# A change to a kernel

A Trainium2 kernel in raw Bass. Each change is traced through the code before it is run; then its result is given, and at the end why.

## The inputs

From the reference program:

~~~python
D_MODEL = 1024
BATCH = 1
SEQ = 1024
DEPTH = 2
DEC_BATCH = 1
DEC_SEQ = 64
PAST_LEN = 256
CHUNK = 64
MIX_W = D_MODEL
W_A = MIX_W // 2
W_B = MIX_W - W_A
HD_A = 64
N_HEADS_A = W_A // HD_A
N_KV_A = 2
N_IDX = 4
IDX_DIM = 64
MAX_TOPK = 256
HD_B = 128
N_HEADS_B = W_B // HD_B
Q_BLOCK = 128
ROPE_THETA = 10000.0
EPS = 1e-6
IDX_SCALE = (IDX_DIM ** -0.5) * (N_IDX ** -0.5)
IN_SIZES = (W_A, N_KV_A * HD_A, N_KV_A * HD_A, W_A,
            N_IDX * IDX_DIM, IDX_DIM, N_IDX,
            W_B, W_B, W_B, W_B)
IN_W = sum(IN_SIZES)
kernel_name = 'hymba_dsa_retention_stream_step'
_drawn_inputs = setup_inputs
def setup_inputs(seed: int = 0) -> dict:
    key = jax.random.key(seed)
    ks = jax.random.split(key, 16)
    f32 = jnp.float32
    D = D_MODEL
    return {
        'x_prompt': jax.random.normal(ks[0], (BATCH, SEQ, D), f32),
        'x_sample': jax.random.normal(ks[1], (DEC_BATCH, DEC_SEQ, D), f32),
        'cache_k_a': jax.random.normal(ks[2], (DEPTH, DEC_BATCH, PAST_LEN, N_KV_A, HD_A), f32),
        'cache_v_a': jax.random.normal(ks[3], (DEPTH, DEC_BATCH, PAST_LEN, N_KV_A, HD_A), f32),
        'cache_kidx_a': jax.random.normal(ks[4], (DEPTH, DEC_BATCH, PAST_LEN, IDX_DIM), f32),
        'state_s_b': 0.5 * jax.random.normal(ks[5], (DEPTH, DEC_BATCH, N_HEADS_B, HD_B, HD_B), f32),
        'c_prompt': jax.random.normal(ks[6], (BATCH, D), f32),
        'c_sample': jax.random.normal(ks[7], (DEC_BATCH, D), f32),
        'w_ada': 0.5 * (D ** -0.5) * jax.random.normal(ks[8], (DEPTH, D, 3 * D), f32),
        'b_ada': 0.02 * jax.random.normal(ks[9], (DEPTH, 3 * D), f32),
        'g_pre': 1.0 + 0.05 * jax.random.normal(ks[10], (DEPTH, D), f32),
        'w_in': (D ** -0.5) * jax.random.normal(ks[11], (DEPTH, D, IN_W), f32),
        'w_out': (MIX_W ** -0.5) * jax.random.normal(ks[12], (DEPTH, MIX_W, D), f32),
        'g_post': 1.0 + 0.05 * jax.random.normal(ks[13], (DEPTH, D), f32),
    }
def setup_inputs(seed=0):
    import zlib
    import numpy as np
    out = dict(_drawn_inputs(seed))
    spreads = {}
    factors = {}
    for name, (base, spread) in spreads.items():
        noise = np.random.default_rng([zlib.crc32(name.encode()), seed]).standard_normal(out[name].shape)
        drawn = base * np.exp(spread * noise) if base else spread * noise
        out[name] = __import__('jax').numpy.asarray(drawn.astype(out[name].dtype))
    for name, factor in factors.items():
        out[name] = (out[name] * factor).astype(out[name].dtype)
    return out
~~~

## The kernel

This version passes the check below. Parts that the changes do not touch are left out, as marked.

~~~python
from contextlib import ExitStack
from itertools import zip_longest
import numpy as np
import concourse.bass as bass
from concourse import mybir
ALU = mybir.AluOpType
ACT = mybir.ActivationFunctionType
F32 = mybir.dt.float32
F32R = mybir.dt.float32r
BF16 = mybir.dt.bfloat16
I32 = mybir.dt.int32
P = 128
D = 1024
KT = D // P
DEPTH = 2
SEQ = 1024
DEC = 64
PAST = 256
PT_ = SEQ // P
NT = PT_ + 1
SAMPLE = PT_
CHUNK = 64
HD = 64
# ... lines 24 to 26 left out
GROUP = 4
NHB = 4
# ... lines 29 to 40 left out
RET0, GATE, ATT0, OUT0, OUT1 = 1, 5, 6, 8, 9
SAMPLE_KEYS = SEQ
KEY_BLOCKS = PT_ + PAST // P + 1
# ... lines 44 to 46 left out
NS = len(SEARCHED)
COUNTS = 32 * NS
def step_of(l, c, t):
    return (l * NCH + c) * NT + t
def lct(g):
    return g // (NCH * NT), g // NT % NCH, g % NT
def kind(g):
    return KIND[lct(g)[1]] if 0 <= g < STEPS else None
# ... lines 55 to 57 left out
        if kind(g) in kinds:
# ... lines 59 to 61 left out
ROPE = ordinals(("idx", "ret", "att"))
RET = ordinals(("ret",))
ATT = ordinals(("att",))
GATES = ordinals(("gate",))
# ... lines 66 to 80 left out
def hidden_turns(i):
    out = []
    if i + 3 < NT:
        out.append((0, i + 3))
    if 0 <= i - 2 < STEPS and lct(i - 2)[1] == OUT1 and lct(i - 2)[0] + 1 < DEPTH:
        out.append((lct(i - 2)[0] + 1, lct(i - 2)[2]))
    return out
# ... lines 88 to 90 left out
def roots_first(i):
    if 0 <= i < STEPS and lct(i)[1] == OUT1:
        l, c, t = lct(i)
        return l, t, 0, 2 if t and l + 1 < DEPTH else 1
    if 0 < i < STEPS and lct(i - 1)[1] == OUT1 and lct(i - 1)[2] == SAMPLE:
        return lct(i - 1)[0], NT, 1, 2
    return None
# ... lines 98 to 111 left out
    return kind(i) in ("idx", "att") and lct(i)[2] == SAMPLE - 1
# ... lines 113 to 120 left out
def last_probs(n):
    g, h = head(n)
    return ("p", g, h, len(att_parts(g)) - 1)
def att_slot(i, q):
    j = i - 1
    if kind(j) == "att":
        n = GROUP * ATT[j] + q
        first = GROUP * (ATT[j] - ATT[j] % (NKV * NT))
        return (n,) + tuple(m if m >= first else None for m in (n - 2, n - 3))
    if kind(j - 1) == "att":
        n = GROUP * (ATT[j - 1] + 1) + q
        last = GROUP * (ATT[j - 1] + 1) - 1
        return (None,) + tuple(m if m <= last else None for m in (n - 2, n - 3))
    return None, None, None
# ... lines 135 to 145 stand in the diff
    return (C + 1) * KT + t if t < KT and C + 1 < DEPTH * NCH else None
def raw_items():
    out = [("w", s) for s in range(KT)]
    for g in range(STEPS):
        if weight_slice(g) is not None:
            out.append(("w", weight_slice(g)))
        out += [("ada", a) for a in ada_slices(g)]
    return out
RAW = raw_items()
RAW_AT = {item: n for n, item in enumerate(RAW)}
def plan_units():
    turns, logits = ["vec"], []
    turns += [("h", 0, t, u) for t in (0, 1) for u in (0, 1)]
    for i in range(-1, STEPS + 2):
        j = i - 1
        t = lct(j)[2]
        for q in range(QUARTERS):
# ... lines 163 to 166 left out
            n, turned, _ = att_slot(i, q)
# ... lines 168 to 180 left out
        for lt in hidden_turns(i):
# ... lines 182 to 185 left out
TURNS, LOGITS = plan_units()
TURN_AT = {key: n for n, key in enumerate(TURNS)}
LOGIT_AT = {key: n for n, key in enumerate(LOGITS)}
PROB_UNITS = {key: n for n, key in enumerate(k for k in TURNS if k[0] == "p")}
RB = 2
RAWS = 3
# ... lines 192 to 206 stand in the diff
class Ring:
    def __init__(self, banks, at, full, taken):
        self.banks, self.at, self.full, self.taken = banks, at, full, taken
# ... lines 210 to 221 left out
    def filled(self, ins, key):
        ins.then_inc(self.full[self.at[key] % RB], 1)
    def take(self, ins, key):
        ins.then_inc(self.taken[self.at[key] % RB], 1)
class Stores:
    def __init__(self, sem):
        self.sem, self.issued = sem, 0
# ... lines 229 to 234 left out
def build(nc, x_prompt, x_sample, cache_k_a, cache_v_a, cache_kidx_a, state_s_b, c_prompt, c_sample,
# ... lines 236 to 239 left out
    with ExitStack() as ctx:
        def sb(name, shape, dt=F32):
            return ctx.enter_context(nc.sbuf_tensor(name, shape, dt))
        def sem(name):
            return ctx.enter_context(nc.semaphore(name))
# ... lines 245 to 247 left out
        hT = sb("hT", [P, KT, NT * P])
# ... lines 249 to 252 left out
        w_raw = sb("w_raw", [P, RAWS, 512])
# ... lines 254 to 257 left out
        U = sb("U", [P, 6016])
        cos_b = sb("cos_b", [P, PT_, 64])
        sin_b = sb("sin_b", [P, PT_, 64])
        ident = sb("ident", [P, P])
        causal = sb("causal", [P, P])
        cols = sb("cols", [P, 4, NHB])
        rows = sb("rows", [P, 4, 384])
        turned = sb("turned", [P, 2, 640])
        by_cos = sb("by_cos", [P, 320])
# ... lines 267 to 270 left out
        silu_c = sb("silu_c", [P, 2 * KT])
# ... lines 272 to 302 left out
        values = U[:, 2048:2048 + 2 * KEY_BLOCKS * HD].rearrange("p (n b e) -> p n b e", n=2, e=HD)
# ... lines 304 to 307 left out
        xt = U[:, 0:2048].rearrange("p (s n) -> p s n", s=2)
        xn = U[:, 2048:4096].rearrange("p (s n) -> p s n", s=2)
        mixed = [score[:, 3584:4096], score[:, 4096:4608]]
# ... lines 311 to 316 stand in the diff
            return score[:, o:o + blocks_of(t)[1] * P]
        def mask(t):
            n = blocks_of(t)[1] * P // 2
            o = sum(blocks_of(u)[1] * P // 2 for u in range(t))
            return score[:, o:o + n].bitcast(BF16)
        def bank(name):
            return ctx.enter_context(nc.psum_tensor(name, [P, 512], F32))
        proj = [bank("proj0"), bank("proj1")]
# ... lines 325 to 335 stand in the diff
        cache_landed = sem("cache_landed")
        vcache_landed = sem("vcache_landed")
        state_landed = sem("state_landed")
# ... lines 339 to 344 left out
        w_hi_ready = sem("w_hi_ready")
        w_lo_ready = sem("w_lo_ready")
        h_hi_ready = sem("h_hi_ready")
# ... lines 348 to 353 stand in the diff
        turn_taken = [sem(f"turn_taken{n}") for n in range(RB)]
        turn_hi = sem("turn_hi")
        logit_full = [sem(f"logit_full{n}") for n in range(RB)]
# ... lines 357 to 360 left out
        pv_done = sem("pv_done")
# ... lines 362 to 366 left out
        x_new = sem("x_new")
        x_squared = sem("x_squared")
# ... lines 369 to 385 left out
        def x_ordinal(l, t):
            return (l + 1) * NT + t
# ... lines 388 to 397 left out
        def raw_value(n):
            return 16 * sum(2 if RAW[m][0] == "w" and KIND[RAW[m][1] // KT % NCH] == "att" else 1
                            for m in range(n % RAWS, n + 1, RAWS))
        block = ctx.enter_context(nc.Block())
        @block.sync
        def _(sp):
# ... lines 404 to 407 left out
            for src in [c_prompt, c_sample]:
                sp.dma_start(vec_rows[r:r + KT, :], src.rearrange("a (k p) -> (a k) p", p=P)).then_inc(tables_landed, 16)
# ... lines 410 to 425 left out
            def load_raw(n):
                what, s = RAW[n]
                if n >= RAWS:
                    before, b = RAW[n - RAWS]
# ... lines 430 to 436 stand in the diff
                    dma = sp.dma_start(dst, w_ada[l, k * P:(k + 1) * P, grp * 512:(grp + 1) * 512])
                else:
                    l, c, k = s // KT // NCH, s // KT % NCH, s % KT
                    src = w_in[l, k * P:(k + 1) * P, :]
                    if KIND[c] == "idx":
                        dma = sp.dma_start(dst[:, 0:324], src[:, Q_I:Q_B])
                    elif KIND[c] == "ret":
                        part = src[:, Q_B:G_END].rearrange("p (s h n) -> p s h n", s=4, h=NHB)
                        dma = sp.dma_start(dst.rearrange("p (s n) -> p s n", s=4), part[:, :, c - RET0, :])
                    elif KIND[c] == "gate":
                        dma = sp.dma_start(dst, src[:, G_A:Q_I])
                    elif KIND[c] == "att":
                        n_ = c - ATT0
                        sp.dma_start(dst[:, 0:256], src[:, 256 * n_:256 * (n_ + 1)]).then_inc(raw_landed[n % RAWS], 16)
                        kv = src[:, K_A:G_A].rearrange("p (s h n) -> p s h n", s=2, h=NKV)
                        dma = sp.dma_start(dst[:, 256:384].rearrange("p (s n) -> p s n", s=2), kv[:, :, n_, :])
                    else:
                        a = (c - OUT0) * 512
                        dma = sp.dma_start(dst, w_out[l, k * P:(k + 1) * P, a:a + 512])
# ... lines 456 to 470 stand in the diff
            ret_stores = Stores(ret_stored)
            state_stores = Stores(state_stored)
# ... lines 473 to 476 left out
            for i in range(-1, STEPS + 2):
                while raw < len(RAW) and i + 2 < STEPS and RAW[raw] in \
                        [("w", weight_slice(g)) for g in (i + 1, i + 2) if g < STEPS] + [("ada", a) for g in (i + 1, i + 2) if g < STEPS for a in ada_slices(g)]:
                    load_raw(raw)
                    raw += 1
                if 4 <= i + 5 < NT:
                    load_input(i + 5)
                if kind(i) in ("idx", "att"):
                    l, c, t = lct(i)
                    src = turned[:, ROPE[i] % 2, 512:512 + HD]
                    sp.wait_ge(rope_done, ROPE[i] + 1)
# ... lines 488 to 497 left out
                if kind(i + 1) in ("idx", "att") and lct(i + 1)[2] == 2:
                    l, c, t = lct(i + 1)
                    before = [k for k in range(i + 1) if has_cache_turn(k)]
                    if before:
                        turns.wait_full(sp, ("cache", before[-1]))
# ... lines 503 to 511 left out
                if kind(i + 1) == "ret" and lct(i + 1)[2] == 4:
                    l, c, _ = lct(i + 1)
                    if c > RET0:
                        sp.wait_ge(out_full, RET[i + 1] // NT * NT)
                        logits.wait_taken(sp, ("kv", step_of(l, c - 1, SAMPLE)))
                    else:
                        turns.wait_taken(sp, ("h", l, SAMPLE, 1))
                    sp.dma_start(state_in, state_s_b[l, 0, c - RET0]).then_inc(state_landed, 16)
# ... lines 520 to 526 left out
                if roots_ret(i - 1) is not None:
                    l, c, t = lct(j)
                    sp.wait_ge(ret_out, RET[j] // 3 + 1)
# ... lines 530 to 564 left out
                if kind(i) == "out" and lct(i)[1] == OUT1:
                    l, c, t = lct(i)
                    n = x_ordinal(l, t)
                    sp.wait_ge(x_new, l * NT + t + 1)
# ... lines 569 to 590 left out
        def _(pe):
            def ada(bank_, l, grp, k, src, a, first, col0):
                for q in range(4):
                    j = grp * 4 + q - col0
                    ins = nc.tensor.matmul(bank_[:, 2 * j:2 * j + 2], src[:, q * P:(q + 1) * P],
                                           silu_c[:, k:2 * KT:KT], start=(first and q == 0), stop=False,
                                           skip_group_check=True)
                ins.then_inc(ada_used, 1)
            def turn(key, pieces):
                turns.wait_free(pe, key)
                for n, piece in enumerate(pieces):
                    ins = nc.tensor.transpose(turns.bank(key)[:, n * P:(n + 1) * P], piece, ident[:])
                turns.filled(ins, key)
            def project(g, quarter):
# ... lines 605 to 611 left out
                for k in range(quarter * per, (quarter + 1) * per):
# ... lines 613 to 618 left out
                    ins = nc.tensor.matmul(out, h_lo[:, g % 2, k, :], hi, start=False, stop=(k == KT - 1))
                if quarter == QUARTERS - 1:
                    ins.then_inc(proj_done, 1)
# ... lines 622 to 638 left out
            def weigh_values(n):
                g, h = head(n)
                l, c, t = lct(g)
                first, nblk = blocks_of(t)
                if h == 0:
                    pe.wait_ge(out_taken, out_ordinal(g))
                if t == SAMPLE:
                    pe.wait_ge(vcache_landed, 16 * (l * NKV + c - ATT0 + 1))
                for p, (a, m) in enumerate(att_parts(g)):
                    turns.wait_taken(pe, ("p", g, h, p))
                    slot = PROB_UNITS[("p", g, h, p)] % PTS
                    for b in range(m // P):
                        kb = a // P + b
                        v = values[:, c - ATT0, first + kb, :]
                        ins = nc.tensor.matmul(out_bank[:, h * HD:(h + 1) * HD], probsT[:, slot, b * P:(b + 1) * P],
                                               v, start=(kb == 0), stop=(kb == nblk - 1))
                    ins.then_inc(pv_done, 1)
                    yield
            def middle(g, q):
# ... lines 658 to 663 left out
                if kind(g) == "idx" and t in SEARCHED:
                    for _ in dot_keys(g, q, t, valid_keys(t)):
                        pass
                if kind(g) == "ret" and q == 1:
                    turns.wait_taken(pe, ("q", g))
                    qk = qkT[:, RET[g] % 3, :]
# ... lines 670 to 673 left out
                    pe.wait_ge(k_dec_ready, RET[g] + 1)
                    logits.filled(nc.tensor.matmul(logits.bank(("kv", g))[:, 0:P], k_dec[:, RET[g] % 2, :],
                                                   rows[:, ROPE[g] % 4, 256:384], start=True, stop=True), ("kv", g))
# ... lines 677 to 683 stand in the diff
                    return
                l, c, t = lct(g)
                r = RET[g]
                pe.wait_ge(out_taken, out_ordinal(g))
                logits.wait_taken(pe, ("att", g))
                ins = nc.tensor.matmul(out_bank[:, 0:P], attm[:, r % 2, :], rows[:, ROPE[g] % 4, 256:384],
                                       start=True, stop=(t == 0))
                if t:
                    if t == SAMPLE:
                        pe.wait_ge(state_landed, 16 * (r // NT + 1))
                        before = state_in
                    else:
                        logits.wait_taken(pe, ("kv", g - 1))
                        before = state[:, r % 3, :]
                    ins = nc.tensor.matmul(out_bank[:, 0:P], qkT[:, r % 3, 0:P], before, start=False, stop=True)
                ins.then_inc(out_full, 1)
            pe.wait_ge(tables_landed, 16 * (7 + 3 * DEPTH))
            nv_rows = 2 * KT + DEPTH * 40
            turns.wait_free(pe, "vec")
            turns.filled(nc.tensor.transpose(turns.bank("vec")[:, 0:nv_rows], vec_rows[0:nv_rows, :],
                                             ident[0:nv_rows, 0:nv_rows]), "vec")
# ... lines 705 to 711 stand in the diff
                    src = xn[:, t % 2, :]
                    turn(("h", l, t, u), [src[:, (4 * u + b) * P:(4 * u + b + 1) * P] for b in range(4)])
            turn_hidden(0, 0)
            turn_hidden(0, 1)
            for i in range(-1, STEPS + 2):
# ... lines 717 to 722 stand in the diff
                    if q == TURN_QUARTER and kind(i) in ("idx", "ret", "att"):
                        pe.wait_ge(rope_done, ROPE[i] + 1)
                        src = turned[:, ROPE[i] % 2, :]
                        turn(("q", i), [src[:, b * P:(b + 1) * P] for b in range(2 if kind(i) == "ret" else 4)])
                        if kind(i) != "ret":
                            turn(("k", i), [src[:, 512:640]])
                    if q == TURN_QUARTER and has_cache_turn(i):
# ... lines 730 to 742 stand in the diff
                        pe.wait_ge(mixed_landed[u], 16 * (l * NT + t + 1))
                        turn(("mix", l, t, u), [mixed[u][:, b * P:(b + 1) * P] for b in range(4)])
                for l, t in hidden_turns(i):
                    turn_hidden(l, t)
                if gate_spread(i):
                    l, s = gate_spread(i)
                    pe.wait_ge(mods_ready, 2)
                    for u in (0, 1):
                        key = ("gg", l, s, u)
                        turns.wait_free(pe, key)
                        for b in range(4):
                            col = post_gate[:, l, 4 * u + b, s:s + 1].to_broadcast([P, P])
                            ins = nc.tensor.matmul(turns.bank(key)[:, b * P:(b + 1) * P], col, ident[:],
                                                   start=True, stop=True)
                        turns.filled(ins, key)
        @block.scalar
        def _(act):
# ... lines 760 to 764 left out
            def square(src, total, signal, value):
                if squared:
                    act.wait_ge(*squared[-1])
                nc.scalar.activation(spare[:], src, ACT.Square, scale=D ** -0.5, accum_out=total).then_inc(signal, 1)
                squared.append((signal, value))
            def split_weights(s):
# ... lines 771 to 773 left out
                act.wait_ge(raw_landed[n % RAWS], raw_value(n))
                if C >= 2:
                    act.wait_ge(proj_done, (C - 1) * NT)
                nc.scalar.activation(w_hi[:, s % WS, 0:w], w_raw[:, n % RAWS, 0:w], ACT.Copy).then_inc(w_hi_ready, 1)
            def split_hidden(g):
# ... lines 779 to 787 left out
                nc.scalar.activation(h_hi[:, g % 2, :, :], hT[:, :, t * P:(t + 1) * P], ACT.Copy).then_inc(h_hi_ready, 1)
            def take_projection(g):
# ... lines 790 to 792 left out
                if kind(g) in ("idx", "ret", "att"):
                    ro = ROPE[g]
                    if ro >= 4:
                        act.wait_ge(rope_done, ro - 3)
                        if ROPE_STEPS[ro - 4] in RET:
                            act.wait_ge(out_full, RET[ROPE_STEPS[ro - 4]] + 1)
                    dst = rows[:, ro % 4, :]
                if kind(g) == "idx":
                    nc.scalar.activation(dst[:, 0:324], src[:, 0:324], ACT.Copy).then_inc(proj_taken, 1)
                elif kind(g) == "ret":
# ... lines 803 to 808 left out
                    nc.scalar.activation(dst[:, 0:384], src[:, 0:384], ACT.Copy).then_inc(proj_taken, 1)
                elif kind(g) == "gate":
                    n = GATES[g]
                    before = sum(1 for k in GATES if k < g and lct(k)[2] % 2 == t % 2)
                    if before:
                        act.wait_ge(gate_stored[t % 2], 16 * before)
                    nc.scalar.activation(gate_a[:, t % 2, :], src[:], ACT.Silu).then_inc(proj_taken, 1)
                elif kind(g) == "att":
                    blk = t if t < SAMPLE else SAMPLE_BLOCK
                    nc.scalar.activation(values[:, c - ATT0, blk, :], src[:, 320:384], ACT.Copy)
                    nc.scalar.activation(dst[:, 0:320], src[:, 0:320], ACT.Copy).then_inc(proj_taken, 1)
                else:
                    half = c - OUT0
                    if half == 0:
                        dst = y0[:, t, :]
                        if t == 0:
                            act.wait_ge(neg_ready, (ATT[g - 3] + 1) * GROUP)
                    else:
                        dst = y1
                        if t:
                            act.wait_ge(x_new, l * NT + t)
                    nc.scalar.activation(dst, src[:], ACT.Copy)
                    square(src[:], squares[:, t, 0, half:half + 1], proj_taken, g + 1)
            def square_x(n):
                t = n % NT
                for u in (0, 1):
                    square(xt[:, n % 2, u * 512:(u + 1) * 512], squares[:, t + 1, 1, u:u + 1], x_squared, 2 * n + u + 1)
# ... lines 836 to 858 left out
            def take_cache(g):
# ... lines 860 to 864 left out
                nc.scalar.activation(keys_hi[:, SAMPLE_KEYS:SAMPLE_KEYS + PAST], turns.bank(("cache", g))[:, 0:PAST],
                                     ACT.Copy).then_inc(turn_hi, 1)
            def take_probs(n):
                g, h = head(n)
                for p, (a, m) in enumerate(att_parts(g)):
# ... lines 870 to 872 left out
                    if u >= PTS:
                        act.wait_ge(pv_done, u - PTS + 1)
                    turns.take(nc.scalar.activation(probsT[:, u % PTS, 0:m], turns.bank(key)[:, 0:m], ACT.Copy), key)
            def middle(g, q):
# ... lines 877 to 886 left out
                n, turned_head, _ = att_slot(g + 1, q)
# ... lines 888 to 895 left out
            def late(g):
                if kind(g) == "ret":
                    r = RET[g]
# ... lines 899 to 901 left out
                    nc.scalar.activation(o_raw[:, r % 6, :], out_bank[:, 0:P], ACT.Copy,
                                         scale=cols[:, 0, lct(g)[1] - RET0:lct(g)[1] - RET0 + 1]).then_inc(out_taken, 1)
            relu_count = [0]
            for t in (0, 1):
                act.wait_ge(x_landed[t % 2], 16)
# ... lines 907 to 912 stand in the diff
            split_hidden(0)
            for i in range(-1, STEPS + 2):
                if i + 2 < STEPS:
                    split_hidden(i + 2)
# ... lines 917 to 922 stand in the diff
                    middle(i - 1, q)
                    if q == TURN_QUARTER and kind(i) in ("idx", "ret", "att"):
                        take_turn(i)
                    if q == TURN_QUARTER and has_cache_turn(i):
# ... lines 927 to 936 stand in the diff
                    for u in (0, 1):
                        key = ("mix", l, t, u)
                        turns.wait_full(act, key)
                        turns.take(nc.scalar.activation(
                            hT[:, 4 * u:4 * u + 4, t * P:(t + 1) * P],
                            turns.bank(key)[:].rearrange("p (k n) -> p k n", k=4), ACT.Copy), key)
                if gate_spread(i):
                    l, s = gate_spread(i)
                    if s:
                        act.wait_ge(x_new, l * NT + SAMPLE)
# ... lines 947 to 960 left out
        def _(pool):
            def lower_weights(s):
                C = s // KT
                w = WIDTH[C % NCH]
                n = RAW_AT[("w", s)]
                pool.wait_ge(w_hi_ready, s + 1)
                nc.gpsimd.tensor_tensor(w_lo[:, s % WS, 0:w], w_raw[:, n % RAWS, 0:w],
                                        w_hi[:, s % WS, 0:w].bitcast(F32), ALU.subtract).then_inc(w_lo_ready, 1)
            def lower_hidden(g):
                t = lct(g)[2]
                pool.wait_ge(h_hi_ready, g + 1)
                nc.gpsimd.tensor_tensor(h_lo[:, g % 2, :, :], hT[:, :, t * P:(t + 1) * P],
                                        h_hi[:, g % 2, :, :].bitcast(F32), ALU.subtract).then_inc(h_lo_ready, 1)
            def times_sin(g):
                t = lct(g)[2]
                ro = ROPE[g]
                heads, half = (2, 64) if kind(g) == "ret" else (5, 32)
                w = heads * 2 * half
# ... lines 979 to 984 stand in the diff
                                        sn, ALU.mult).then_inc(sin_done, 1)
            roots = [0]
            def take_roots(lo, hi):
                n = roots[0]
                pool.wait_ge(means_ready, n + 1)
                nc.gpsimd.tensor_tensor(rstd[:, n % 2, lo:hi], means[:, n % 2, lo:hi],
                                        minus_half[:].to_broadcast([P, hi - lo]), ALU.pow).then_inc(rstd_ready, 1)
                roots[0] += 1
            def gate_retained(g):
                r = RET[g]
                a, b = r % 6 - 2, r % 9 - 2
                pool.wait_ge(ret_normed, r // 3 + 1)
                nc.gpsimd.tensor_tensor(o_raw[:, a:a + 3, :], o_raw[:, a:a + 3, :], gate_b[:, b:b + 3, :],
                                        ALU.mult).then_inc(ret_out, 1)
            nc.gpsimd.memset(minus_half[:], -0.5).then_inc(consts_set, 1)
            pool.wait_ge(consts_set, 1)
            for t in range(2):
                take_roots(1, 2)
            for s in range(KT):
                lower_weights(s)
            take_roots(1, 2)
# ... lines 1006 to 1017 stand in the diff
                    take_roots(0, 3)
                if roots_ret(i - 1) is not None:
                    gate_retained(roots_ret(i - 1))
                if kind(i + 1) in ("idx", "ret", "att"):
                    times_sin(i + 1)
        @block.vector
        def _(dve):
            done = [0]
            last = [None]
            def do(ins):
                ins.then_inc(dve_done, 1)
                done[0] += 1
                last[0] = (dve_done, done[0])
                return done[0]
            def signal(ins, sem_, value):
                ins.then_inc(sem_, 1)
# ... lines 1034 to 1038 left out
            def fence():
                if last[0] is not None:
                    dve.wait_ge(*last[0])
# ... lines 1042 to 1048 left out
            def mean_squares(t, lo, hi):
                q = squares[:, t, lo:hi, :]
                if hi == 2:
                    dve.wait_ge(x_squared, 2 * norms[0] + 2)
# ... lines 1053 to 1057 left out
            def rope(g):
                l, c, t = lct(g)
                ro = ROPE[g]
                heads, half = (2, 64) if kind(g) == "ret" else (5, 32)
                w = heads * 2 * half
                cs = cos_b[:, t if t < SAMPLE else PAST // P, 0:64:64 // half].unsqueeze(1).to_broadcast([P, 2 * heads, half])
                src = rows[:, ro % 4, 0:w].rearrange("p (h n) -> p h n", n=half)
# ... lines 1065 to 1073 stand in the diff
                    do(nc.vector.tensor_scalar(w_idx[:, t % 4, :], rows[:, ro % 4, 320:324], IDX_SCALE, None, ALU.mult))
                if ro >= 2:
                    turns.wait_full(dve, ("q" if ROPE_STEPS[ro - 2] in RET else "k", ROPE_STEPS[ro - 2]))
# ... lines 1077 to 1083 stand in the diff
                                      for x in (bc, bs) for k in (0, 1))
                    do(nc.vector.tensor_tensor(dst[:, :, :, 0, :], c0, s1, ALU.subtract))
                    signal(nc.vector.tensor_tensor(dst[:, :, :, 1, :], c1, s0, ALU.add), rope_done, ro + 1)
                    return
                dst = turned[:, ro % 2, 0:w].rearrange("p (h s n) -> p h s n", s=2, n=half)
                do(nc.vector.tensor_tensor(dst[:, :, 0, :], bc[:, :, 0, :], bs[:, :, 1, :], ALU.subtract))
                signal(nc.vector.tensor_tensor(dst[:, :, 1, :], bc[:, :, 1, :], bs[:, :, 0, :], ALU.add),
                       rope_done, ro + 1)
            def lower(key):
# ... lines 1093 to 1096 left out
                if key[0] == "cache":
                    at = slice(SAMPLE_KEYS, SAMPLE_KEYS + PAST)
                    take(turns, nc.vector.tensor_tensor(keys_lo[:, at], src[:, 0:PAST], keys_hi[:, at].bitcast(F32),
# ... lines 1100 to 1110 left out
            def weigh_relus(g, h):
# ... lines 1112 to 1115 left out
                for p, (a, m) in enumerate(parts):
# ... lines 1117 to 1119 left out
                    if h == 0:
                        fence()
                        ins = nc.vector.tensor_scalar(acc, src, w, None, ALU.mult)
                    else:
                        dve.wait_ge(relu_used, n + 1 - len(parts))
                        ins = nc.vector.scalar_tensor_tensor(acc, src, w, acc, ALU.mult, ALU.add)
# ... lines 1126 to 1132 left out
            def count_pass(n):
# ... lines 1134 to 1140 left out
                ins = nc.vector.tensor_scalar(found[:, n % 2, 0:valid_keys(t)], s,
# ... lines 1142 to 1177 left out
            def retain(g):
# ... lines 1179 to 1190 left out
                if t == 0:
                    ins = nc.vector.tensor_copy(state[:, (r + 1) % 3, :], kv)
                else:
                    if t == SAMPLE:
                        dve.wait_ge(state_landed, 16 * (r // NT + 1))
                        before, keep = state_in, gamma ** DEC
                    else:
                        logits.wait_taken(dve, ("kv", g - 1))
                        before, keep = state[:, r % 3, :], gamma ** P
# ... lines 1200 to 1205 left out
                    ins = nc.vector.scalar_tensor_tensor(after, before, keep, kv, ALU.mult, ALU.add)
# ... lines 1207 to 1219 left out
            def norm_retained(g):
                r = RET[g]
                dve.wait_ge(rstd_ready, ret_unit[0] + 1)
                for k in range(3):
                    s = r % 6 - 2 + k
                    ins = nc.vector.tensor_scalar(o_raw[:, s, :], o_raw[:, s, :], mean_var[:, s, 0:1],
# ... lines 1226 to 1228 left out
                signal(ins, ret_normed, r // 3 + 1)
            def row_maxima(g, h):
                l, c, t = lct(g)
                n = ATT[g] * GROUP + h
                if n >= 3:
                    turns.wait_full(dve, last_probs(n - 3))
                for p, (a, m) in enumerate(key_parts(blocks_of(t)[1] * P)):
                    key = ("l", g, h, p)
                    fence()
# ... lines 1238 to 1240 left out
                        row_max[:, n % 4, p - 1:p] if p else LOWEST, ALU.add, ALU.max, row_max[:, n % 4, p:p + 1]), key)
                fence()
                signal(nc.vector.tensor_scalar(neg_max[:, n % 4:n % 4 + 1], row_max[:, n % 4, p:p + 1], -ATT_SCALE,
# ... lines 1244 to 1254 stand in the diff
                signal(nc.vector.tensor_tensor(dst.rearrange("p (h e) -> p h e", e=HD),
                                               out_bank[:, 0:256].rearrange("p (h e) -> p h e", e=HD),
                                               inv_sum[:].unsqueeze(2).to_broadcast([P, GROUP, HD]), ALU.mult),
                       out_taken, out_ordinal(g) + 1)
                dve.wait_ge(gate_landed[n % 2], 16 * (n // 2 + 1))
                fence()
                signal(nc.vector.tensor_tensor(dst, dst, gate_in[:, n % 2, :], ALU.mult), att_ready, n + 1)
            def norm_x(l, t, unit):
# ... lines 1263 to 1268 left out
                signal(nc.vector.tensor_scalar(xn[:, t % 2, :], xt[:, n % 2, :], root(unit, 1), None, ALU.mult),
                       xn_ready, n + 1)
            def take_hidden(l, t):
                s = int(t == SAMPLE)
                if l:
                    dve.wait_ge(h_lo_ready, step_of(l - 1, OUT1, t) + 1)
                    dve.wait_ge(mods_ready, 2)
                else:
                    dve.wait_ge(mods_ready, 1)
                for u in (0, 1):
                    key = ("h", l, t, u)
                    turns.wait_full(dve, key)
                    for b in range(4):
                        k = 4 * u + b
                        ins = nc.vector.tensor_scalar(hT[:, k, t * P:(t + 1) * P], turns.bank(key)[:, b * P:(b + 1) * P],
                                                      pre_scale[:, l, k, s:s + 1], pre_shift[:, l, k, s:s + 1],
                                                      ALU.mult, ALU.add)
                        if b < 3:
                            do(ins)
                    take(turns, ins, key)
            def add_residual(l, t, unit):
                n = x_ordinal(l, t)
                s = int(t == SAMPLE)
                dve.wait_ge(proj_taken, step_of(l, OUT1, t) + 1)
# ... lines 1293 to 1303 left out
            def column(l, which):
                a = 2 * KT + 40 * l + (0, 24, 32)[which]
                return vec[:, a:a + (24, 8, 8)[which]].unsqueeze(2)
            def both(ap):
                return ap.to_broadcast([P, KT, 2])
            def modulate(l, src, a, what, dst):
                sums = src[:, 2 * a:2 * a + 2 * KT].rearrange("p (k s) -> p k s", s=2)
                return nc.vector.tensor_tensor(dst[:, l], sums, both(column(l, 0)[:, what * KT:(what + 1) * KT, :]), ALU.add)
# ... lines 1312 to 1314 left out
            dve.wait_ge(tables_landed, 16 * (7 + 3 * DEPTH))
            input_units = {}
            norms = [0]
            ret_unit = [0]
# ... lines 1319 to 1325 stand in the diff
            signal(nc.vector.scalar_tensor_tensor(pre_scale[:, 0], pre_scale[:, 0], 1.0, both(column(0, 1)),
                                                  ALU.add, ALU.mult), mods_ready, 1)
            take_hidden(0, 0)
            norm_x(0, 2, mean_squares(3, 1, 2))
            take_hidden(0, 1)
            for i in range(-1, STEPS + 2):
                if roots_first(i):
                    l, t, lo, hi = roots_first(i)
# ... lines 1334 to 1339 stand in the diff
                t = lct(j)[2]
                passes_here = list(search_range(lct(j)[0], j)) if kind(j) in ("ret", "gate") else []
                half = len(passes_here) // 2
                for q in range(QUARTERS):
                    if q == 0 and kind(i) in ("idx", "ret", "att"):
                        rope(i)
                    if q == 0 and roots_ret(i - 1) is not None:
                        norm_retained(roots_ret(i - 1))
                    if q == 0:
                        for n in passes_here[:half]:
# ... lines 1350 to 1352 left out
                    if kind(j) == "ret" and q == 1:
# ... lines 1354 to 1367 left out
                if kind(j) in ("ret", "gate"):
                    if final_tile(j) is not None:
                        if final_tile(j) == SEARCHED[0]:
                            dve.wait_ge(ret_stored, 16 * NHB * NT // 3 * (lct(j)[0] + 1))
                        finish_mask(final_tile(j))
                        if final_tile(j) == SEARCHED[0]:
                            for t in range(SEARCHED[0]):
                                do(nc.vector.memset(mask(t), 0.0))
                                fence()
                                do(nc.vector.memset(mask(t)[0:CHUNK, (t + 1) * P - CHUNK:(t + 1) * P], -BIG))
                if roots_first(i):
                    l, t, lo, hi = roots_first(i)
                    if hi == 2:
                        norm_x(l + 1, t - 1, unit)
# ... lines 1382 to 1392 stand in the diff
                    do(modulate(1, spare, 2 * KT, 1, pre_scale))
                    do(modulate(1, spare, 3 * KT, 2, post_gate))
                    fence()
                    do(nc.vector.scalar_tensor_tensor(pre_scale[:, 1], pre_scale[:, 1], 1.0, both(column(1, 1)),
                                                      ALU.add, ALU.mult))
                    do(nc.vector.tensor_tensor(post_gate[:, 0], post_gate[:, 0], both(column(0, 2)), ALU.mult))
                    signal(nc.vector.tensor_tensor(post_gate[:, 1], post_gate[:, 1], both(column(1, 2)), ALU.mult),
                           mods_ready, 2)
def rope_tables(half):
    inv = np.float32(10000.0) ** (-np.arange(half, dtype=np.float32) * np.float32(2.0) / np.float32(2 * half))
    ang = np.arange(SEQ, dtype=np.float32)[:, None] * inv.astype(np.float32)[None, :]
    return [np.ascontiguousarray(f(ang).astype(np.float32).reshape(PT_, P, half).transpose(1, 0, 2))
            for f in (np.cos, np.sin)]
def decay_columns():
    out = np.zeros((P, 4, NHB))
# ... lines 1408 to 1435 left out
~~~

## The check

Each version is built for the chip and then run in the instruction-level simulator with its race detector on. The run must end, and the outputs must be finite and agree with the reference within bounds. A version can fail by a data race, a semaphore race, a deadlock, NaN or inf, wrong values, a read of memory that it has not written, or a refusal by the build. The simulator fills memory that was never written with NaN and refuses most reads of bytes that still belong to an earlier tile. The race detector takes semaphore waits and drains, with what follows from them, as order. Queue order serves between TensorE's matmuls and transposes, except in the row-tile case below; on another engine it does not order a compute instruction's write after an earlier compute instruction's read, whatever the distance. It also counts as data races, when nothing orders them, two engines on one PSUM bank and 32-partition quadrant, reads included; two matmuls from different row tiles of one tiling mode into one bank and quadrant; and two Pool instructions in which different Q7 cores both read or both write the same 16 partitions, the cores being counted from each operand's start partition. A wait on an engine's compute instruction covers its earlier compute instructions. Most reads of SBUF or PSUM bytes last written under another tensor's name are refused, padding included.

## Change 1, to the kernel above

~~~diff
--- before.py
+++ after.py
@@ -135,11 +135,11 @@
 ADA_FIRST = [(0, grp, k) for k in range(KT) for grp in range(4)]
 ADA_LATER = [(0, grp, k) for k in range(KT) for grp in (4, 5)] + \
             [(l, grp, k) for l in range(1, DEPTH) for k in range(KT) for grp in range(6)]
-ADA_STEP0 = step_of(0, RET0, 0)
-ADA_PER_STEP = 2
+ADA_QUOTA = {step_of(0, RET0, 0) + n: 2 for n in range(NHB * NT)}
 def ada_slices(g):
-    a = (g - ADA_STEP0) * ADA_PER_STEP
-    return range(a, min(a + ADA_PER_STEP, len(ADA_LATER))) if g >= ADA_STEP0 and a < len(ADA_LATER) else range(0)
+    before = sum(n for k, n in ADA_QUOTA.items() if k < g)
+    return range(before, min(before + ADA_QUOTA.get(g, 0), len(ADA_LATER)))
+assert sum(ADA_QUOTA.values()) >= len(ADA_LATER)
 ADA_END = max(g for g in range(STEPS) if len(ada_slices(g)))
 def weight_slice(g):
     C, t = g // NT, g % NT
@@ -192,15 +192,15 @@
 WS = 2 * KT
 ADAS = 9
 PTS = 3
+QUOTAS = (6.3, 5.9)
 def search_range(l, g):
     _, c, t = lct(g)
-    quota = [5 + (t % 4 > 0) for _ in range(NHB) for t in range(NT)]
-    rest = COUNTS - sum(quota)
-    quota += [rest // 2, rest - rest // 2]
+    even = QUOTAS[l]
+    ends = [min(COUNTS, int((n + 1) * even)) if n <= NHB * NT else COUNTS for n in range((NHB + 1) * NT)]
     n = (c - RET0) * NT + t
-    if kind(g) not in ("ret", "gate") or n >= len(quota):
+    if kind(g) not in ("ret", "gate"):
         return range(0)
-    return range(sum(quota[:n]), sum(quota[:n + 1]))
+    return range(ends[n - 1] if n else 0, ends[n])
 def final_tile(g):
     _, c, t = lct(g)
     return SEARCHED[t - 2] if c == GATE and t >= 2 else None
@@ -311,6 +311,7 @@
         gate_row = U[:, 4096:5120]
         y1 = U[:, 5120:5632]
         y0 = score[:, 0:SCORE_COLS].rearrange("p (t n) -> p t n", t=NT)
+        ada_rows = hT[0:2, 4:8, 512:1024]
         ada_raw = score[:, 0:SCORE_COLS].rearrange("p (t n) -> p t n", t=ADAS)
         def scores(t):
             o = score_offset(t)
@@ -325,11 +326,13 @@
         spare = bank("spare")
         out_bank = bank("out_bank")
         logit_banks = [bank("logit0"), bank("logit1")]
+        ada_banks = proj + logit_banks
         turn_banks = [bank("turn0"), bank("turn1")]
         tables_landed = sem("tables_landed")
         raw_landed = [sem(f"raw_landed{n}") for n in range(RAWS)]
         ada_landed = [sem(f"ada_landed{n}") for n in range(ADAS)]
         ada_used = sem("ada_used")
+        ada_rows_ready = sem("ada_rows_ready")
         x_landed = [sem(f"x_landed{n}") for n in range(2)]
         mixed_landed = [sem(f"mixed_landed{n}") for n in range(2)]
         gate_landed = [sem(f"gate_landed{n}") for n in range(2)]
@@ -348,6 +351,7 @@
         h_lo_ready = sem("h_lo_ready")
         proj_done = sem("proj_done")
         proj_taken = sem("proj_taken")
+        cos_done = sem("cos_done")
         sin_done = sem("sin_done")
         rope_done = sem("rope_done")
         turn_full = [sem(f"turn_full{n}") for n in range(RB)]
@@ -430,7 +434,7 @@
                     if before == "w":
                         sp.wait_ge(w_lo_ready, b + 1)
                     else:
-                        sp.wait_ge(ada_used, len(ADA_FIRST) + b + 1)
+                        sp.wait_ge(ada_used, len(ADA_FIRST) + 1 + b + 1)
                 dst = w_raw[:, n % RAWS, :]
                 if what == "ada":
                     l, grp, k = ADA_LATER[s]
@@ -456,15 +460,16 @@
                 dma.then_inc(raw_landed[n % RAWS], 16)
             load_input(0)
             load_input(1)
+            raw = 0
             for a, (l, grp, k) in enumerate(ADA_FIRST):
                 if a >= ADAS:
                     sp.wait_ge(ada_used, a - ADAS + 1)
                 sp.dma_start(ada_raw[:, a % ADAS, :], w_ada[l, k * P:(k + 1) * P, grp * 512:(grp + 1) * 512])\
                   .then_inc(ada_landed[a % ADAS], 16)
-            raw = 0
-            while raw < KT:
-                load_raw(raw)
-                raw += 1
+                if a >= 5 and a % 2 and raw < KT:
+                    load_raw(raw)
+                    raw += 1
+            assert raw == KT
             load_input(2)
             load_input(3)
             value_stores = Stores(value_stored)
@@ -677,7 +682,9 @@
                 n, turned_head, weighed = att_slot(g + 1, q)
                 for _ in zip_longest(dot_keys(g, q, t, blocks_of(t)[1] * P) if n is not None else (),
                                      turn_probs(turned_head) if turned_head is not None else (),
-                                     weigh_values(weighed) if weighed is not None else ()):
+                                     ()):
+                    pass
+                for _ in weigh_values(weighed) if weighed is not None else ():
                     pass
             def late(g):
                 if kind(g) != "ret":
@@ -705,7 +712,15 @@
             turns.wait_taken(pe, "vec")
             for a, (l, grp, k) in enumerate(ADA_FIRST):
                 pe.wait_ge(ada_landed[a % ADAS], 16 * (a // ADAS + 1))
-                ada(out_bank, l, grp, k, ada_raw[:, a % ADAS, :], a, a == 0, 0)
+                nc.tensor.matmul(ada_banks[grp][0:2, :], silu_c[:, k:2 * KT:KT], ada_raw[:, a % ADAS, :],
+                                 start=(k == 0), stop=(k == KT - 1)).then_inc(ada_used, 1)
+            for grp in range(4):
+                pe.wait_ge(ada_rows_ready, grp + 1)
+                for q in range(4):
+                    j = 4 * grp + q
+                    ins = nc.tensor.transpose(out_bank[:, 2 * j:2 * j + 2], ada_rows[:, grp, q * P:(q + 1) * P],
+                                              ident[0:2, 0:2])
+            ins.then_inc(ada_used, 1)
             def turn_hidden(l, t):
                 pe.wait_ge(xn_ready, l * NT + t + 1)
                 for u in (0, 1):
@@ -717,6 +732,13 @@
                 for q in range(QUARTERS):
                     if i + 1 < STEPS:
                         project(i + 1, q)
+                    for a in ada_slices(i + 1)[q:q + 1]:
+                        l, grp, k = ADA_LATER[a]
+                        n = RAW_AT[("ada", a)]
+                        if a == 0:
+                            pe.wait_ge(x_squared, 2 * NT)
+                        pe.wait_ge(raw_landed[n % RAWS], raw_value(n))
+                        ada(spare, l, grp, k, w_raw[:, n % RAWS, :], a, a == 0, 16 if l == 0 else -8)
                     if q == 0:
                         late(i - 2)
                     middle(i - 1, q)
@@ -730,13 +752,6 @@
                         n = sum(1 for k in range(i + 1) if has_cache_turn(k))
                         pe.wait_ge(cache_landed, 32 * n)
                         turn(("cache", i), [cache_rows[:, b].rearrange("p s e -> p (s e)") for b in range(2)])
-                for a in ada_slices(i + 1):
-                    l, grp, k = ADA_LATER[a]
-                    n = RAW_AT[("ada", a)]
-                    if a == 0:
-                        pe.wait_ge(x_squared, 2 * NT)
-                    pe.wait_ge(raw_landed[n % RAWS], raw_value(n))
-                    ada(spare, l, grp, k, w_raw[:, n % RAWS, :], a, a == 0, 16 if l == 0 else -8)
                 if mixed_turn(i):
                     l, t = mixed_turn(i)
                     for u in (0, 1):
@@ -907,6 +922,9 @@
                 square_x(t)
             for s in range(KT):
                 split_weights(s)
+            for grp in range(4):
+                act.wait_ge(ada_used, len(ADA_FIRST) - 4 + grp + 1)
+                nc.scalar.activation(ada_rows[:, grp, :], ada_banks[grp][0:2, :], ACT.Copy).then_inc(ada_rows_ready, 1)
             for t in (2, 3):
                 act.wait_ge(x_landed[t % 2], 32)
                 square_x(t)
@@ -917,6 +935,10 @@
                 if i + 1 < STEPS:
                     if weight_slice(i + 1) is not None:
                         split_weights(weight_slice(i + 1))
+                if roots_first(i) and roots_first(i)[3] == 2:
+                    l, c, t = lct(i - 1)
+                    act.wait_ge(x_new, l * NT + t + 1)
+                    square_x(x_ordinal(l, t))
                 for q in range(QUARTERS):
                     if q == 0:
                         late(i - 2)
@@ -927,10 +949,6 @@
                         take_cache(i)
                 if i + 1 < STEPS:
                     take_projection(i + 1)
-                if kind(i) == "out" and lct(i)[1] == OUT1 and lct(i)[0] + 1 < DEPTH:
-                    l, c, t = lct(i)
-                    act.wait_ge(x_new, l * NT + t + 1)
-                    square_x(x_ordinal(l, t))
                 if mixed_turn(i):
                     l, t = mixed_turn(i)
                     act.wait_ge(h_lo_ready, step_of(l, OUT0 - 1, t) + 1)
@@ -979,6 +997,11 @@
                 pool.wait_ge(proj_taken, g + 1)
                 if ro:
                     pool.wait_ge(rope_done, ro)
+                if kind(g) == "ret":
+                    cs = cos_b[:, t if t < SAMPLE else PAST // P, :].unsqueeze(1).to_broadcast([P, 2 * heads, half])
+                    nc.gpsimd.tensor_tensor(by_cos[:, 0:w].rearrange("p (h n) -> p h n", n=half),
+                                            rows[:, ro % 4, 0:w].rearrange("p (h n) -> p h n", n=half), cs, ALU.mult)\
+                      .then_inc(cos_done, 1)
                 sn = sin_b[:, t if t < SAMPLE else PAST // P, 0:64:64 // half].unsqueeze(1).to_broadcast([P, 2 * heads, half])
                 nc.gpsimd.tensor_tensor(by_sin[:, 0:w].rearrange("p (h n) -> p h n", n=half),
                                         rows[:, ro % 4, 0:w].rearrange("p (h n) -> p h n", n=half),
@@ -1006,12 +1029,12 @@
             lower_hidden(0)
             pool.wait_ge(tables_landed, 16 * (7 + 3 * DEPTH))
             for i in range(-1, STEPS + 2):
-                if roots_first(i):
-                    take_roots(*roots_first(i)[2:])
                 if roots_input(i) is not None:
                     take_roots(1, 2)
                 if i + 2 < STEPS:
                     lower_hidden(i + 2)
+                if roots_first(i):
+                    take_roots(*roots_first(i)[2:])
                 if i + 1 < STEPS and weight_slice(i + 1) is not None:
                     lower_weights(weight_slice(i + 1))
                 if roots_ret(i) is not None:
@@ -1065,9 +1088,12 @@
                 bc = by_cos[:, 0:w].rearrange("p (h s n) -> p h s n", s=2, n=half)
                 bs = by_sin[:, 0:w].rearrange("p (h s n) -> p h s n", s=2, n=half)
                 dve.wait_ge(proj_taken, g + 1)
-                if ro:
-                    dve.wait_ge(rope_done, ro)
-                do(nc.vector.tensor_tensor(by_cos[:, 0:w].rearrange("p (h n) -> p h n", n=half), src, cs, ALU.mult))
+                if kind(g) == "ret":
+                    dve.wait_ge(cos_done, RET[g] + 1)
+                else:
+                    if ro:
+                        dve.wait_ge(rope_done, ro)
+                    do(nc.vector.tensor_tensor(by_cos[:, 0:w].rearrange("p (h n) -> p h n", n=half), src, cs, ALU.mult))
                 if kind(g) == "idx":
                     if HILO[g] >= 4 and relu_count[0]:
                         dve.wait_ge(relu_used, relu_count[0])
@@ -1077,7 +1103,8 @@
                     if keys_stored_before(g):
                         dve.wait_ge(key_stored[ro % 2], keys_stored_before(g))
                 dve.wait_ge(sin_done, ro + 1)
-                fence()
+                if kind(g) != "ret":
+                    fence()
                 if kind(g) != "ret":
                     dst = turned[:, ro % 2].rearrange("p (h c s n) -> p h c s n", c=2, s=2, n=half)
                     c0, c1, s0, s1 = (x[:, :, k, :].unsqueeze(2).to_broadcast([P, heads, 2, half])
@@ -1244,11 +1271,10 @@
                                                None, ALU.mult), neg_ready, n + 1)
             def finish_attention(g):
                 n = ATT[g]
-                dve.wait_ge(pv_done, PROB_UNITS[last_probs(n * GROUP + 3)] + 1)
                 dve.wait_ge(probs_ready, (n + 1) * GROUP)
-                fence()
                 do(nc.vector.reciprocal(inv_sum[:], row_sum[:, n % 2, :]))
                 fence()
+                dve.wait_ge(pv_done, PROB_UNITS[last_probs(n * GROUP + 3)] + 1)
                 if n >= 2:
                     dve.wait_ge(att_stored[n % 2], 16 * (n // 2))
                 dst = att_out[:, n % 2, :]
@@ -1319,7 +1345,7 @@
             for t in (0, 1):
                 norm_x(0, t, mean_squares(t + 1, 1, 2))
             turns.wait_taken(dve, "vec")
-            dve.wait_ge(ada_used, len(ADA_FIRST))
+            dve.wait_ge(ada_used, len(ADA_FIRST) + 1)
             do(modulate(0, out_bank, 0, 0, pre_shift))
             signal(modulate(0, out_bank, KT, 1, pre_scale), out_taken, 1)
             fence()
@@ -1334,6 +1360,9 @@
                     if lo == 0:
                         dve.wait_ge(proj_taken, i + 1)
                     unit = mean_squares(t, lo, hi)
+                for l, t in hidden_turns(i - 1):
+                    if l:
+                        take_hidden(l, t)
                 if roots_input(i) is not None:
                     unit = mean_squares(roots_input(i) + 1, 1, 2)
                 j = i - 1
@@ -1382,11 +1411,12 @@
                     if lo == 0:
                         add_residual(l, t, unit)
                 for l, t in hidden_turns(i):
-                    take_hidden(l, t)
+                    if l == 0:
+                        take_hidden(l, t)
                 if roots_input(i) is not None:
                     norm_x(0, roots_input(i), unit)
                 if i + 1 == ADA_END:
-                    dve.wait_ge(ada_used, len(ADA_FIRST) + len(ADA_LATER))
+                    dve.wait_ge(ada_used, len(ADA_FIRST) + 1 + len(ADA_LATER))
                     fence()
                     do(modulate(0, spare, 0, 2, post_gate))
                     do(modulate(1, spare, KT, 0, pre_shift))
~~~

### Trace

1. Hunks in order.
- `ADA_QUOTA` replaces the formula for `ada_slices`.
- `QUOTAS` reshapes `search_range`.
- `ada_rows` names `hT[0:2, 4:8, 512:1024]`; `ada_banks` names proj and logit banks; new semaphores `ada_rows_ready`, `cos_done`.
- SP: `ada_used` threshold +1; first eight `load_raw` interleaved with ADA_FIRST.
- PE: `weigh_values` runs after the zip; first modulation is row-wise with transposes into `out_bank`; later `ada` moves into the quarter loop.
- ACT: copies to `ada_rows`; `square_x` for layer 1 moves from the end of step i to the start of the next.
- Pool: cosine product for ret; `take_roots` moves behind `lower_hidden`.
- DVE: rope waits, `finish_attention` wait order, `ada_used` thresholds, layer-1 `take_hidden` moves to the top of the next step.

2. Do the ada ranges still match? ADA_LATER holds 16 + 48 = 64. Quotas cover steps 9 to 44, 72 in all. Step 9 gives range(0,2), step 40 gives range(62,64), step 41 gives range(64,64), and g below 9 gives range(0,0). ADA_END stays 40. Closed.

3. Search: layer 0 gives `int(6.3)=6`, then 12, up to `int(37*6.3)=233` at n = 36, capped by COUNTS, and COUNTS for later gate tiles. Ranges are contiguous from 0. The definitions of SEARCHED and `final_tile` tiles' timing are partly left out; at n = 37 all counts are complete and `final_tile` first needs t = 2, n = 38. Closed.

4. Start-up. The last matmuls are a = 28..31, for grp 0..3, raising `ada_used` to 29..32. ACT waits `32 - 4 + grp + 1` = 29..32, matching. Each group has its own bank, so `start=(k == 0)` clears nobody else. ACT writes `ada_rows`, [2,4,512] in fp32; PE waits `ada_rows_ready` 1..4 before transposing a [2,128] piece with `ident[0:2, 0:2]` into two columns of `out_bank`. DVE waits 33. The next writers of `hT` tiles 4 to 7 follow on DVE, behind that wait. PE itself waited for all four copies, so projections into those banks are ordered.

5. Can start-up lock? SP issues `load_raw(0..7)` at a = 5,7,...,19. `load_raw(3)` at a = 11 needs `w_lo_ready` 1, from Pool after two `take_roots`, fed by DVE's `mean_squares` for tiles 0 and 1, which stand before the `ada_used` wait. ACT's `split_weights` needs no ADA result. No cycle.

6. SP's raw ring: the third-last item, if ada b, needs `32 + 1 + b + 1`; ada b raises the semaphore to 33 + b + 1. Equal. PE's use at quarter 0 or 1 of step i needs loads that SP may issue in its step i-1. No cycle visible.

7. Cosine on Pool: `by_cos` is written after `rope_done >= ro`, which covers DVE's previous reads. DVE waits `cos_done` RET[g]+1, and `sin_done`. The two Pool products read `rows` and tables from the same start partition, so cores match. Non-ret steps write on DVE after `rope_done`. In `finish_attention` the `row_sum` producer is covered by `probs_ready`, and the fence after the reciprocal remains. Closed.

8. Now the three moves around OUT1. Write S_t for step OUT1, tile t, layer 0. DVE at the top of S_8: `roots_first` = (0,8,0,2), so `mean_squares` executes `dve.wait_ge(x_squared, 2 * norms[0] + 2)`. Nine input norms plus tiles 0..6 make norms 16, so the value is 34. ACT raises x_squared to 2n+u+1 with n = 16, u = 1, also 34: tile 7's second square. In the new code that square is issued at ACT's step S_8, since `roots_first(i)[3] == 2` and `lct(i - 1)` is tile 7.

9. What does ACT have to finish in S_7? Its last block is `if gate_spread(i)`, with `act.wait_ge(x_new, l * NT + SAMPLE)` for s = 1. The body of `gate_spread` is left out, so where can it fall? The x_new value 8 needs `add_residual` of tile 7, which needs `take_projection(S_7)`, issued by ACT in S_6; an earlier step would have locked the passing code. In S_8, PE puts "gg" after the h turns of tile 6; DVE's old order ran `add_residual` for the sample, which needs the sample's gate, before `take_hidden`, so that also would have locked. Only S_6 or S_7 remain.

10. Case S_7. PE in S_7 runs `hidden_turns(S_7)` = (1, 5), filling both turn banks, then `turns.wait_free(pe, ("gg", 0, 1, 0))`, with RB = 2, which needs h(1,5,0) taken. The take is now at DVE's top of S_8, in `for l, t in hidden_turns(i - 1)`, and stands after `unit = mean_squares(t, lo, hi)`. Chain: ACT in S_7 waits for gg full; PE waits for h taken; DVE waits for x_squared 34; ACT issues that only in S_8. The cycle is closed. Formerly the square stood before `gate_spread` in S_7 and `take_hidden` in DVE's S_7, so it opened on both sides.

11. Case S_6. ACT at the end of S_6 waits for x_new 8, raised by DVE at the end of S_7. DVE at the top of S_7 waits for x_squared 32, tile 6's square, which ACT now issues in S_7. That is a cycle too. Does anything else square tile 6 or 7? Only the moved block calls `square_x` for layer 1. None opens it.

12. `take_roots` behind `lower_hidden(i + 2)`: at S_7 it needs hT of layer 1 tile 0, taken by S_0 + 3. That alone locks nothing.

13. Weighing: the start-up, cosine and ring changes close. The moved square and moved `take_hidden`, taken with the sample's gate spread at the end of layer 0, form a cycle in each placement that the passing code permits. It does not depend on timing. The one reserve is the unseen tail of the ACT gate block, which has to wait for gg to write the gate row. The forecast is a run that stops with ACT, PE and DVE waiting on each other.

Verdict before the run: it deadlocks (chance of passing: 22 in 100).

### Result

The version deadlocked.

~~~text
DeadlockException: Deadlock detected!
simulate(): machine quiescent with 43 timeline(s) still parked — deadlock:
  core 0 I-14706: parked on SemWait { wait: SyncWait { sync_type: semaphore, id: 139, ant_name: Some("turn_full0"), wait_mode: sem_ge_imm, wait_value: Some(125), wait_reg: None }, receive_overhead_ns: 8 }
  core 0 I-17331: parked on SemWait { wait: SyncWait { sync_type: semaphore, id: 132, ant_name: Some("h_hi_ready"), wait_mode: sem_ge_imm, wait_value: Some(92), wait_reg: None }, receive_overhead_ns: 35 }
  core 0 I-20871: parked on SemWait { wait: SyncWait { sync_type: semaphore, id: 158, ant_name: Some("x_squared"), wait_mode: sem_ge_imm, wait_value: Some(34), wait_reg: None }, receive_overhead_ns: 7 }
  core 0 I-7252: parked on SemWait { wait: SyncWait { sync_type: semaphore, id: 141, ant_name: Some("turn_taken0"), wait_mode: sem_ge_imm, wait_value: Some(124), wait_reg: None }, receive_overhead_ns: 29 }
[cut]
~~~

## Trying a fix

Step 10 found this cycle. In the printed lines, cut after four of 43, ACT waits for `turn_full0` 125, PE for `turn_taken0` 124, DVE for `x_squared` 34. Taking layer 1's hidden turns before `mean_squares` opens it and keeps both moves.

~~~diff
--- before.py
+++ after.py
@@ -1356,4 +1356,7 @@
             take_hidden(0, 1)
             for i in range(-1, STEPS + 2):
+                for l, t in hidden_turns(i - 1):
+                    if l:
+                        take_hidden(l, t)
                 if roots_first(i):
                     l, t, lo, hi = roots_first(i)
@@ -1361,7 +1364,4 @@
                         dve.wait_ge(proj_taken, i + 1)
                     unit = mean_squares(t, lo, hi)
-                for l, t in hidden_turns(i - 1):
-                    if l:
-                        take_hidden(l, t)
                 if roots_input(i) is not None:
                     unit = mean_squares(roots_input(i) + 1, 1, 2)
~~~

`take_hidden(1, 5)` needs only tile 5's old `h_lo_ready`, `mods_ready` and turns that PE filled before the gate spread. It then frees the bank, ACT leaves its gate block and issues tile 7's square, and `x_squared` reaches 34. The sample's square follows `x_new` 9 in the same way. No count or turn order changes. The remaining risk is a race or a layer-1 fault that the stop hid, which weighs little. Chance of passing: 83 in 100.

The patched version passed the check.

The run confirms that freeing the banks before the `x_squared` wait opens the lock; the patched version was not run on a chip. The patch cures the fault and keeps ACT's move of the square, but it does not keep both moves. In the old code only `norm_x` under `roots_input(i)` and the block for `i + 1 == ADA_END` stood between `take_hidden` at the end of step i and the top of step i+1. Neither should run in the steps of layer 1's takes: ADA_END is 40, and `roots_input`, whose body is left out, serves the input tiles. So DVE's stream has these takes back where they were before the change, ahead of `mean_squares`. Putting the square back before ACT's `gate_spread` block would also open the cycle. That `turn_full0` 125 belongs to the gate spread rests on left-out lines.

## Why change 1 failed

The rule comes from the code: in-order streams joined in a cycle of semaphore waits never move. The debugging page of the Trainium skill names unsatisfiable waits as a cause of hangs, so a chip would hang too (not run). Before the change, ACT issued tile 7's square ahead of its `gate_spread` block, and DVE took the hidden turns at the end of the step in which PE filled them.

The trace in hindsight. Step 10 decided it. Steps 9 to 11 rested on the left-out body of `gate_spread` and on ACT's left-out block. The result settles which case happened: DVE is parked on 34, not on the 32 of step 11. The patched version also ran through the start-up, cosine and ring changes under the simulator, all together, so no run tested one of them alone.

To carry over. When a producer's signal or a consumer's bank release moves to a later place in its stream, check whether a wait on that signal stands before the release, and whether another engine needs the freed bank before it can let the signal be issued.
